# A change to a kernel

A Trainium2 kernel in Tile. Each change is traced through the code before it is run; then its result is given, and at the end why.

## The inputs

From the reference program:

~~~python
D_MODEL = 1024
BATCH = 1
SEQ = 1024
DEPTH = 1
GRID_W = 64
CTX_LEN = 256
S5_WIDTH = 512
S5_GROUP_CH = 16
S5_GROUPS = S5_WIDTH // S5_GROUP_CH
S5_STATE = 64
DT_MIN = 1e-3
DT_MAX = 1e-1
CONV_WIDTH = 512
CONV_K = 3
N_EXPERT_GROUPS = 4
EXPERTS_PER_GROUP = 8
N_EXPERTS = N_EXPERT_GROUPS * EXPERTS_PER_GROUP
EXPERT_FF = 512
TOP_K_IN_GROUP = 2
EXPERT_BLOCK = 128
IN_PROJ_WIDTH = S5_WIDTH + 3 * CONV_WIDTH + 2 * D_MODEL
ALPHA = (2.0 * DEPTH) ** 0.25
BETA = (8.0 * DEPTH) ** -0.25
LN_EPS = 1e-6
POS_BASE = 10000.0
kernel_name = 'hybrid_s5_shortconv_hmoe_prefix_block'
~~~

The reference program's inputs, by name, type and shape:

~~~text
x: float32 [1, 1024, 1024]
c: float32 [1, 1024]
ctx: float32 [1, 256, 1024]
c_ctx: float32 [1024]
w_ada: float32 [1, 1024, 6144]
b_ada: float32 [1, 6144]
w_in: float32 [1, 1024, 4096]
s5_log_dt_f: float32 [1, 32]
s5_a_re_f: float32 [1, 32, 64]
s5_a_im_f: float32 [1, 32, 64]
s5_b_re_f: float32 [1, 32, 64, 16]
s5_b_im_f: float32 [1, 32, 64, 16]
s5_c_re_f: float32 [1, 32, 16, 64]
s5_c_im_f: float32 [1, 32, 16, 64]
s5_log_dt_b: float32 [1, 32]
s5_a_re_b: float32 [1, 32, 64]
s5_a_im_b: float32 [1, 32, 64]
s5_b_re_b: float32 [1, 32, 64, 16]
s5_b_im_b: float32 [1, 32, 64, 16]
s5_c_re_b: float32 [1, 32, 16, 64]
s5_c_im_b: float32 [1, 32, 16, 64]
s5_d: float32 [1, 32, 16]
s5_w_glu_val: float32 [1, 512, 1024]
s5_w_glu_gate: float32 [1, 512, 1024]
conv_w: float32 [1, 3, 512]
conv_w_out: float32 [1, 512, 1024]
w_o: float32 [1, 1024, 1024]
ln1_g: float32 [1, 1024]
ln1_b: float32 [1, 1024]
router_w_group: float32 [1, 1024, 4]
router_b_group: float32 [1, 4]
router_w_expert: float32 [1, 1024, 32]
router_b_expert: float32 [1, 32]
exp_w_gate: float32 [1, 32, 1024, 512]
exp_w_up: float32 [1, 32, 1024, 512]
exp_w_down: float32 [1, 32, 512, 1024]
ln2_g: float32 [1, 1024]
ln2_b: float32 [1, 1024]
~~~

## The kernel

This version passes the check below. Parts that the changes do not touch are left out, as marked.

~~~python
import math
from itertools import count
from contextlib import ExitStack
import concourse.bass as bass
import concourse.tile as tile
from concourse import mybir
from concourse.masks import make_identity
from concourse._compat import with_exitstack
F32 = mybir.dt.float32
F32R = mybir.dt.float32r
BF16 = mybir.dt.bfloat16
I32 = mybir.dt.int32
AF = mybir.ActivationFunctionType
ALU = mybir.AluOpType
AX = mybir.AxisListType
PSUM = bass.MemoryType.PSUM
DRAM = bass.MemoryType.DRAM
P = 128
T = 1024
D = 1024
NT = T // P
NK = D // P
NE = 32
FF = 512
NPAIR = 16
CH = 8
NJ = T // CH
NJC = 32
ALPHA = 2.0 ** 0.25
EPS = 1e-6
SLOTS = 128
NB = 8
BIG = 128.0
HUGE = 1e30
MAGIC = 12582912.0
# ... lines 36 to 43 left out
def block_kernel(ctx: ExitStack, tc: tile.TileContext, I, out):
    nc = tc.nc
    V, S, G, PE = nc.vector, nc.scalar, nc.gpsimd, nc.tensor
    def pool(stack, name, bufs=1, **kw):
        return stack.enter_context(tc.tile_pool(name=name, bufs=bufs, reuse_waits="tile", **kw))
# ... lines 49 to 51 left out
    def dram(name, shape, dtype=F32):
        return scratch.tile(shape, dtype, tag=name, name=name)
    def sb(pl, name, shape, dtype=F32, **kw):
        return pl.tile(shape, dtype, tag=kw.pop("tag", name), name=name, **kw)
# ... lines 56 to 65 left out
    ident = sb(const, "ident", [P, P])
# ... lines 67 to 75 left out
    S.activation(sc, sc, AF.Silu)
    def split(hi, lo, src, eng=None):
        S.activation(hi, src, AF.Copy)
        (eng or V).tensor_tensor(lo, src, hi.bitcast(F32), op=ALU.subtract)
    def mm3(ps, a, b, first, last):
        PE.matmul(ps, a[0], b[0], start=first, stop=False)
        PE.matmul(ps, a[0], b[1], start=False, stop=False)
        PE.matmul(ps, a[1], b[0], start=False, stop=last)
    def warm(ps, us):
        for _ in range(round(us / 0.425)):
            PE.matmul(ps[:, 0:256], ident, ident.unsqueeze(1).to_broadcast([P, 2, P]), start=True, stop=True)
    def ln_stats(pl, src):
        st = sb(pl, "st", [P, 2, 6])
        V.bn_stats(st[:, 0, :], src[:, 0:512])
        V.bn_stats(st[:, 1, :], src[:, 512:1024])
        mv = sb(pl, "mv", [P, 2])
        V.bn_aggr(mv, st)
        ve = sb(pl, "ve", [P, 1])
        V.tensor_scalar(ve, mv[:, 1:2], EPS, None, op0=ALU.add)
        rs = sb(pl, "rs", [P, 1])
        G.tensor_tensor(rs, ve, neghalf, op=ALU.pow)
        return mv[:, 0:1], rs
# ... lines 98 to 116 left out
    MARK = object()
    def prep_small(sp, sa, sbm):
        sh = [P, 2, NPAIR]
        def t(name):
            return sb(sp, name, sh, bufs=1)
        are, aim = sa[:, 0:2, :], sa[:, 2:4, :]
# ... lines 123 to 237 left out
        def bro(ap):
            return ap.unsqueeze(3).to_broadcast([P, 2, NPAIR, 16])
# ... lines 240 to 254 left out
    GN, DN = 6, 4
    RW, XT, XN, MR = {}, {}, {}, {}
    SEQ = [0, 1, 2, ("c", 0), ("c", 1), 3, 4, 5, 6, 7]
    def load_x(x):
        if x < len(SEQ):
            k = SEQ[x]
            XT[x] = sb(lp, "xt", [P, D], bufs=4)
            ld(XT[x], I["x"][k] if type(k) is int else I["ctx"][k[1]])
    def load_g(g):
        RW["g", g] = sb(rawp, "raw", [P, 2, NK, P], bufs=GN)
        ld(RW["g", g], I["w_ada"][2 * g:2 * g + 2].rearrange("n p k c -> p n k c"))
    def load_d(d):
        RW["d", d] = sb(rawp, "rawd", [P, NK, P], bufs=DN)
        ld(RW["d", d], I["w_ada"][2 * GN + d])
    def load_u(i):
        RW["u", i] = sb(ep, "raw", [P, 2, 512], bufs=2)
        ld(RW["u", i], I["w_u"][i])
    mt_ps = sb(ps1, "mt", [P, 16, 2])
    ROW = {}
    def ada_pe(g):
        w = RW.pop(("g", g))
        pr = sb(ps1, "pu", [P, 512], bufs=2)
        for k in range(NK):
            PE.matmul(pr[0:2, 0:256], sc[:, k, :], w[:, :, k, :], start=(k == 0), stop=(k == NK - 1))
        ROW[g] = sb(rawp, "row", [2, 256], bufs=3)
        S.activation(ROW[g], pr[0:2, 0:256], AF.Copy)
        if g:
            ada_tp(g - 1)
    def ada_tp(g):
        for z in range(2):
            PE.transpose(mt_ps[:, 2 * g + z, :], ROW[g][:, z * P:(z + 1) * P], ident[0:2, 0:2])
    def ada_dve(d):
        w = RW.pop(("d", d))
        acc = sb(rawp, "acc", [P, 2, P], bufs=DN)
        for k in range(NK):
            for v in range(2):
                if k == 0:
                    V.tensor_scalar(acc[:, v], w[:, 0, :], sc[:, 0, v:v + 1], None, op0=ALU.mult)
                else:
                    V.scalar_tensor_tensor(acc[:, v], w[:, k, :], sc[:, k, v:v + 1], acc[:, v], op0=ALU.mult, op1=ALU.add)
                yield
        ACC.append(acc)
    def ada_sum(d):
        for v in range(2):
            PE.matmul(mt_ps[:, 2 * GN + d, v:v + 1], ACC[d][:, v], ones, start=True, stop=True)
    ACC = []
    PP = {}
    def pos_pe(x):
        if x < len(SEQ) and type(SEQ[x]) is int:
            PP[x] = sb(ps1, "pp", [P, 512], bufs=2)
            PE.matmul(PP[x], sel[:, SEQ[x], :], cemb, start=True, stop=True)
    def pos_pool(x):
        if x < len(SEQ) and type(SEQ[x]) is int:
            G.tensor_tensor(XT[x][:, 0:512], XT[x][:, 0:512], posr, op=ALU.add)
    def ln_a(x):
        if x >= len(SEQ):
            return
        xt = XT[x]
        if x in PP:
            V.tensor_add(xt[:, 512:1024], xt[:, 512:1024], PP.pop(x))
            ld(xs_d[SEQ[x]], xt)
        MR[x] = ln_stats(lp, xt)
    def ln_n(x):
        if x < len(SEQ):
            XN[x] = sb(lp, "xn", [P, D], bufs=3)
            V.tensor_scalar(XN[x], XT.pop(x), *MR.pop(x), op0=ALU.subtract, op1=ALU.mult)
    TM = {}
    TP = {}
    def ln_p(x):
        if x < len(SEQ):
            xn = XN.pop(x)
            for q in range(2):
                TP[x, q] = sb(ps1, "tp", [P, 4, P], bufs=3)
                if q == 0 and x in (0, 2, 5):
                    warm(TP[x, q].rearrange("p a b -> p (a b)"), (0.85, 0, 2.1, 0, 0, 1.3)[x])
                for z in range(4):
                    PE.transpose(TP[x, q][:, z, :], xn[:, (4 * q + z) * P:(4 * q + z + 1) * P], ident)
    def ln_m(x):
        if x < len(SEQ):
            which = 0 if type(SEQ[x]) is int else 1
            for q in range(2):
                pt = TP.pop((x, q))
                TM[x, q] = sb(lp, "tm", [P, 4, P], bufs=3)
                for z in range(4):
                    c = 4 * q + z
                    S.activation(TM[x, q][:, z, :], pt[:, z, :], AF.Identity,
                                 scale=modT[:, 8 + c, which:which + 1], bias=modT[:, c, which:which + 1])
    def ln_t(x):
        ln_p(x)
        ln_m(x)
    def ln_h(x, q, eng):
        if x >= len(SEQ):
            return
        k = SEQ[x]
        off = k * P if type(k) is int else CO + k[1] * P
        tm = TM.pop((x, q))
        a, b = hh[:, 4 * q:4 * q + 4, off:off + P], hl[:, 4 * q:4 * q + 4, off:off + P]
        V.tensor_copy(a, tm)
        eng.tensor_tensor(b, tm, a.bitcast(F32), op=ALU.subtract)
    wuh = sb(wup, "wuh", [P, NK, 512], F32R)
    wul = sb(wup, "wul", [P, NK, 512], F32R)
    def split_u(i, eng):
        split(wuh[:, 2 * i:2 * i + 2], wul[:, 2 * i:2 * i + 2], RW.pop(("u", i)), eng)
    def gemm_x(i, mid=None):
        pu = sb(ps1, "pu", [P, 512], bufs=2)
        if mid:
            warm(pu, 1.3)
        for k in range(NK):
            if mid and k == 4:
                mid()
            mm3(pu, (hh[:, k, i * P:(i + 1) * P], hl[:, k, i * P:(i + 1) * P]), (wuh[:, k, :], wul[:, k, :]), k == 0, k == NK - 1)
        S.activation(uj[:, :, i, :], pu.rearrange("p (g c) -> p g c", c=16), AF.Copy)
    UT, UC = {}, {}
    def ctx_gemm(m):
        pu = sb(ps1, "pu", [P, 512], bufs=2)
        for k in range(NK):
            mm3(pu[:, 0:256], (wuh[:, k, m * P:(m + 1) * P], wul[:, k, m * P:(m + 1) * P]),
                (hh[:, k, CO:T], hl[:, k, CO:T]), k == 0, k == NK - 1)
        UT[m] = sb(lp, "ut", [P, 256])
        S.activation(UT[m], pu[:, 0:256], AF.Copy)
    def ctx_t1(m):
        UC[m] = ucj[m % 2]
        for q in range(2):
            pt = sb(ps1, "tp", [P, 4, P], bufs=3)
            for z in range(4):
                s_ = 4 * q + z
                PE.transpose(pt[0:NJC, z, :], UT[m][:, s_ * NJC:(s_ + 1) * NJC], ident)
            V.tensor_copy(UC[m][:, :, 4 * q:4 * q + 4, :].rearrange("p g s c -> p s g c"),
                          pt[0:NJC].rearrange("p s (g c) -> p s g c", c=16))
    def ctx_t2(m):
        pt = sb(ps1, "tp", [P, 512], bufs=3)
        for z in range(8):
            PE.transpose(pt[:, z * NJC:(z + 1) * NJC], UC[m][:, z].rearrange("p s c -> p (s c)"), ident[0:NJC, 0:NJC])
        split(uch[:, 8 * m:8 * m + 8], ucl[:, 8 * m:8 * m + 8], pt[:, 0:256].rearrange("p (a b) -> p a b", a=8))
    UNITS = [("m", 0), ("m", 1), ("m", 2)]
# ... lines 390 to 392 left out
    COL = {"z": 0, "b": 4, "c": 8, "m": 12}
    UW, WS = {}, {}
    def load_unit(i):
        if i < len(UNITS):
            UW[i] = sb(rawq, "raw", [P, NK, P])
            ld(UW[i], I["w_r"][COL[UNITS[i][0]] + UNITS[i][1]])
    def split_unit(i, eng=G):
        if i < len(UNITS):
            WS[i] = sb(wq, "wh", [P, NK, P], F32R), sb(wq, "wl", [P, NK, P], F32R)
            split(*WS[i], UW.pop(i), eng)
    CO = T - 2 * P
    small = prep_small(lp, sa, sbm)
    def chain(*gens):
        for g in gens:
            yield from g
    def run(g):
        for _ in g:
            pass
    def weave2(*gens):
        live = list(gens)
        while live:
            for g in list(live):
                if next(g, live) is live:
                    live.remove(g)
# ... lines 417 to 437 left out
    def take(g, n):
        for _ in range(n):
            if next(g, MARK) is MARK:
                return
            yield
# ... lines 443 to 476 left out
    hl = sb(hp, "hl", [P, NK, T], F32R)
# ... lines 478 to 503 left out
        for _ in take(small, (12, 0, 1, 1, 1, 1, 1, 2, 40, 0)[x]):
# ... lines 505 to 523 left out
    def half_mm(i, n):
        pg = sb(psg, f"g{n}", [P, 512])
        wh, wl = WS[i]
        for k in range(NK):
            mm3(pg, (wh[:, k, :], wl[:, k, :]), (hh[:, k, n * 512:(n + 1) * 512], hl[:, k, n * 512:(n + 1) * 512]),
                k == 0, k == NK - 1)
        if n:
            del WS[i]
        return pg
    CV = {}
    def post(i, n, pg):
# ... lines 535 to 544 left out
        elif kind == "c":
            v = CV[m][0]
            V.tensor_mul(v[:, c], pg, v[:, c])
            if n:
# ... lines 549 to 552 left out
                L = T - P
                def edge(t_, t0):
                    return t_[:, t0 * P:(t0 + 1) * P].rearrange("p (r j) -> p r j", j=8)
# ... lines 556 to 564 left out
    DF = []
    def later(dst, src):
        DF.append((dst, src))
    def flush():
        for dst, src in DF:
            ld(dst, src)
        DF.clear()
    def half(before=(), after=()):
# ... lines 573 to 595 left out
    QN = 4
    full = [P, QN, CH, 16]
# ... lines 598 to 603 left out
        def pw(r):
            return tab[:, d, r, sl, lo:lo + CH].unsqueeze(3).to_broadcast(full)
        def mt(ap):
            return ap[:, sl].unsqueeze(2).to_broadcast(full)
# ... lines 608 to 639 left out
        rr = []
# ... lines 641 to 662 left out
            rh, rl = (sb(sk, f"r{x}{d}", [P, QN, 2, P], F32R) for x in "hl")
# ... lines 664 to 669 left out
        kh, kl = (sb(sk, f"k{x}", [32, QN, 272], F32R) for x in "hl")
# ... lines 671 to 673 left out
    def prep_m(q):
        for s in range(CH):
            ld(w_d[q][:, :, s * 16:(s + 1) * 16, 256:384].rearrange("n g c x -> (n g) c x"),
               k_d[q].rearrange("n q (h c) x -> (n q h) c x", h=2)[:, :, (8 - s) * 16:(16 - s) * 16])
        yield
    AR = {}
    def ada_to(raw, pl):
        AR["raw"], AR["pl"] = raw, pl
    BR = {}
# ... lines 683 to 687 left out
            BR[q // 2] = [sb(AR["pl"], "br", [1, 2 * P])]
# ... lines 689 to 691 left out
            acc = sb(AR["pl"], "acc", [P, P])
# ... lines 693 to 697 left out
            BR[q // 2].append(sb(AR["pl"], "mr", [1, 2 * P]))
# ... lines 699 to 710 left out
    AQ = []
    def ada_start():
        g_ = next(aq, None)
        if g_ is not None:
            AQ.append(g_)
            next(g_)
    def ada_slot(more, lag=0):
        while len(AC) > lag:
            next(AC.pop(0), None)
        if AQ:
            AC.append(AQ.pop(0))
            next(AC[-1])
        if more:
            ada_start()
    AC = []
    ada_to((rawq, "raw"), acp)
    HP = 20
    before, after = [[] for _ in range(HP + 8)], [[] for _ in range(HP + 8)]
# ... lines 729 to 755 left out
    WT, UP, VJ = {}, {}, {}
    def in_w(pr):
        if pr < NPAIR:
            WT[pr] = sb(s5w, "w", [P, 2, 2, 384], F32R, bufs=3)
            for n in range(2):
                ld(WT[pr][:, n].bitcast(F32), w_d[pr // 4][n, 2 * (pr % 4):2 * (pr % 4) + 2].rearrange("g s c -> s g c"))
    def in_a(pr, pt):
        for h in range(2):
            g = 2 * pr + h
            PE.transpose(pt[:, h * P:(h + 1) * P], uj[:, g].rearrange("p s c -> p (s c)"), ident)
        uh, ul = sb(s5w, "uh", [P, 2, P], F32R), sb(s5w, "ul", [P, 2, P], F32R)
        split(uh, ul, pt[:, 0:256].rearrange("p (a b) -> p a b", a=2))
        UP[pr] = uh, ul
    def in_b(pr):
# ... lines 770 to 788 left out
    def in_c(pr, pt):
# ... lines 790 to 792 left out
        for dr in range(4):
            PE.transpose(pv[:, dr, :], vj[:, dr].rearrange("p a b -> p (a b)"), ident)
        for dr in range(4):
            PE.transpose(pc[:, dr, :], vjc[:, dr].rearrange("p a b -> p (a b)"), ident[0:NJC, 0:NJC])
        for d in range(2):
            for src, dst, n in ((pv, vs, NJ), (pc, vc, NJC)):
                s_ = src[:, 2 * d:2 * d + 2, :]
                o_ = dst[:, 1:n + 1, :].rearrange("p j (d r q) -> p d r q j", d=2, r=2)[:, d, :, pr, :]
                if n == NJ:
# ... lines 802 to 804 left out
    def scan_step(buf, i):
        cur, new = (buf[:, i + x, :].rearrange("p (d r q) -> p d r q", d=2, r=2) for x in range(2))
        t = [sb(s5w, f"sa{d}", [P, 2, 2, NPAIR], bufs=2) for d in range(2)]
        for d in range(2):
            V.tensor_tensor(t[d], cur[:, d].unsqueeze(2).to_broadcast([P, 2, 2, NPAIR]), kc[:, d], op=ALU.mult)
        for r in range(2):
            for d in range(2):
                V.tensor_tensor(new[:, d], new[:, d], t[d][:, r], op=ALU.add)
# ... lines 813 to 820 left out
        pt = sb(pst, "t", [P, 512])
# ... lines 822 to 831 left out
    def scans():
        for i in range(NJC):
            scan_step(vc, i)
            yield
        V.tensor_copy(vs[:, 0, :], vc[:, NJC, :])
        yield
        for i in range(NJ):
            scan_step(vs, i)
            yield
    sc_ = scans()
    def steps(n):
        for _ in range(n):
            next(sc_, None)
        yield
# ... lines 846 to 856 left out
    RS = {}
    def ro_w(pr):
        if pr < NPAIR:
            for h in range(2):
                s_ = slice(64 * h, 64 * h + 64)
                for n in range(2):
                    ld(rpad[pr % 2][s_, n, :, h * P:(h + 1) * P].bitcast(F32), r_d[n, pr, s_])
    def ro_a(pr):
        if pr < NPAIR:
            sh_, sl_ = RS[pr] = sb(rp, "ssh", [P, 4, P], F32R), sb(rp, "ssl", [P, 4, P], F32R)
            for d in range(2):
                src = vs[:, 0:NJ, :].rearrange("p j (d r q) -> p d r q j", d=2, r=2)[:, d, :, pr, :]
                if d == 1:
                    src = src[:, :, ::-1]
                split(sh_[:, 2 * d:2 * d + 2], sl_[:, 2 * d:2 * d + 2], src, V if d and pr > 12 else G)
        yield
    def ro_b(pr):
        r = rpad[pr % 2]
        sh_, sl_ = RS.pop(pr)
        py = sb(pst, "t", [P, 512])[:, 0:256]
        warm(py, {0: 1.7, 9: 1.3, 12: 1.3, 13: 4.0, 15: 0.85}.get(pr, 0))
        for dr in range(4):
            mm3(py, (sh_[:, dr, :], sl_[:, dr, :]), (r[:, 0, dr, :], r[:, 1, dr, :]), dr == 0, dr == 3)
# ... lines 880 to 905 left out
    gts = ExitStack()
    gt = pool(gts, "gt", 2, side="right")
    ph4 = ExitStack()
    ga = pool(ph4, "ga", 3, side="right")
# ... lines 910 to 917 left out
    def ya_t(m):
        for q in range(2):
            pt = sb(pst, "t", [P, 4, P])
            for z in range(4):
                PE.transpose(pt[:, z, :], ys[:, m, 4 * q + z, :], ident)
            split(yh[:, m, q * 512:(q + 1) * 512], yl[:, m, q * 512:(q + 1) * 512], pt.rearrange("p a b -> p (a b)"))
    WN = ("w_cout", "w_gate", "w_val")
    GR, WG, SG, PS = {}, {}, {}, {}
    def glu_load(m, xs=(1, 2, 0)):
        for x in xs if m < NK else ():
            GR[m, x] = sb(ga, "gr", [P, 4, P])
            ld(GR[m, x], I[WN[x]][m])
    def glu_split(m, xs=(1, 2, 0), eng=V):
        for x in xs if m < NK else ():
            WG[m, x] = sb(gw if x else gw2, f"wh{x}", [P, 4, P], F32R), sb(gw if x else gw2, f"wl{x}", [P, 4, P], F32R)
            split(*WG[m, x], GR.pop((m, x)), eng)
    def vb_load(i):
        GR["v", i] = sb(ga, "gr", [P, 512])
        ld(GR["v", i], vb_d[i // 2, :, (i % 2) * 512:(i % 2 + 1) * 512])
    def vb_split(i, eng):
        m, c = i // 2, slice((i % 2) * 512, (i % 2 + 1) * 512)
        split(vh[:, m, c], vl[:, m, c], GR.pop(("v", i)), eng)
    def sig_load(m, n):
        if m < NK:
            SG[m, n] = sb(gt, "sga", [P, 512]), sb(gt, "sgb", [P, 512])
            for t_, r in zip(SG[m, n], (m, 8 + m)):
                ld(t_, sig_d[r, :, n * 512:(n + 1) * 512])
    def glu_mm(m, n, x, ks=range(4)):
        if ks[0] == 0:
            PS[m, n, x] = sb(psA, ("po", "pg")[x], [P, 512]) if x < 2 else sb(pst, "t", [P, 512])
        a, b = WG[m, x]
        rh, rl = (yh, yl) if x else (vh, vl)
        c = slice(n * 512, (n + 1) * 512)
        for k in ks:
            mm3(PS[m, n, x], (a[:, k, :], b[:, k, :]), (rh[:, k, c], rl[:, k, c]), k == 0, k == 3)
    def glu_post(m, n):
        sga, sgb = SG.pop((m, n))
        po, pg, pv = (PS.pop((m, n, x)) for x in range(3))
        sgm = sb(gt, "sgm", [P, 512])
        S.activation(sgm, pg, AF.Sigmoid)
        V.tensor_mul(sgm, sgm, sga)
        V.tensor_mul(sgb, po, sgb)
        V.tensor_mul(sga, pv, sgm)
        V.tensor_add(sga, sga, sgb)
        for z in range(4):
            split(MG[4 * n + z][:, 0, m, :], MG[4 * n + z][:, 1, m, :], sga[:, z * P:(z + 1) * P])
    VO = [0, 2, 4, 6, 1, 3, 5, 7]
    vl_ = iter(VO)
    def vb_step(i, eng):
        vb_split(VO[i], eng)
        x = next(vl_, None)
        if x is not None:
            vb_load(x)
    glu_load(0, (0,))
# ... lines 972 to 1022 left out
    MG = [sb(bigp, "raw", [P, 2, NK, P], F32R) for _ in range(NT)]
# ... lines 1024 to 1027 left out
    for m in range(NK):
# ... lines 1029 to 1033 left out
        for n in range(2):
# ... lines 1035 to 1044 left out
            if m == 4 and n == 0:
                OW = [sb(hia, "hi", [P, D]) for _ in range(3)]
# ... lines 1047 to 1055 left out
    op = pool(ph5, "wo", side="right")
    q1 = pool(ph5, "rq", side="right")
    def granule(x, dtype=F32R):
        a, b = (hip if x < NK - 3 else hia, lop) if x < NK else (hi2, lo2)
        return sb(a, "hi", [P, D], dtype), sb(b, "lo", [P, D], dtype)
# ... lines 1061 to 1065 left out
    WO = [None] * NK
    def wo_hi(i):
        WO[i] = granule(i)
        S.activation(WO[i][0], OW[i], AF.Copy)
    def wo_lo(i, eng):
        eng.tensor_tensor(WO[i][1], OW[i], WO[i][0].bitcast(F32), op=ALU.subtract)
# ... lines 1072 to 1078 left out
    psb = pool(ph5, "psb", 2, space=PSUM)
    lg = sb(q1, "lg", [P, NT, 36])
    NX = 3
    ld(xgs[0], mod_d[0].partition_broadcast(P))
    TT, X1, H2, XA_ = {}, {}, {}, {}
    def load_xa(i):
        XA_[i] = sb(gt, "sga", [P, 512]), sb(gt, "sgb", [P, 512])
        for n in range(2):
            ld(XA_[i][n], xs_d[i, :, n * 512:(n + 1) * 512])
# ... lines 1088 to 1091 left out
    bc = {}
    for n, nm in ((1, "sh2"), (2, "sc2")):
        bc[nm] = sb(op, nm, [P, D])
        ld(bc[nm], mod_d[n].partition_broadcast(P))
    V.tensor_scalar(bc["sc2"], bc["sc2"], 1.0, None, op0=ALU.add)
    rw = sb(op, "rw", [P, NK, 36])
    ld(rw, I["w_rt"])
    rb = sb(op, "rb", [P, 36])
    ld(rb, I["b_rt"].partition_broadcast(P))
    ii = sb(o2, "ht", [P, NK, P], bufs=1)[:, 0:2].rearrange("p a b -> p (a b)").bitcast(I32)
    G.iota(ii, [[1, 2 * P]], base=0, channel_multiplier=0)
    V.tensor_copy(iota, ii)
    V.tensor_copy(iotab, ii)
    i128 = sb(q1, "i128", [P, 8])
    V.tensor_scalar(i128, iota[:, 0:8], -BIG, None, op0=ALU.add)
    io8 = iota[:, 0:8]
    pid = nbm
    G.iota(pid, [[0, 1]], base=0, channel_multiplier=1)
    pidf = sb(q1, "pidf", [P, 1])
    V.tensor_copy(pidf, pid)
    lt = sb(q1, "lt", [P, P], BF16)
    V.tensor_scalar(lt, iota[:, 0:P], pidf, None, op0=ALU.is_gt)
    onb = sb(q1, "onb", [P, P], BF16)
    V.memset(onb, 1.0)
    mb = sb(q1, "mb", [P, NT, NE], BF16)
    V.tensor_scalar(vals[:, :, :, 0].rearrange("p a b -> p (a b)"), pidf.to_broadcast([P, 2 * NT]), 1.0, None, op0=ALU.add)
    V.tensor_copy(vals[:, :, :, 1], iota[:, 0:NT].unsqueeze(2).to_broadcast([P, NT, 2]))
    V.tensor_copy(vals[:, :, :, 2], iota[:, 0:2].unsqueeze(1).to_broadcast([P, NT, 2]))
    def pick(pl, i):
        rr = sb(pl, "rr", [P, 2, 6, NE], BF16, bufs=3)
        return rr, V.tensor_tensor(rr, k2[:, i].unsqueeze(2).to_broadcast([P, 2, 6, NE]),
                                   vals[:, i].unsqueeze(3).to_broadcast([P, 2, 6, NE]), op=ALU.mult)
    WB = []
    def place(pl, i, b0, rr, ps):
        oa = sb(pl, "oa", [P, 2, 2 * P], BF16, bufs=3)
        if b0:
            yield V.scalar_tensor_tensor(oa, iota.unsqueeze(1).to_broadcast([P, 2, 2 * P]), float(SLOTS * b0),
                                         rank[:, i].unsqueeze(2).to_broadcast([P, 2, 2 * P]), op0=ALU.add, op1=ALU.is_equal)
        else:
            for x in range(2):
                yield V.tensor_scalar(oa[:, x], iotab, rank[:, i, x:x + 1], None, op0=ALU.is_equal)
        if not b0:
            warm(WB[0], 0.85)
        place_pe(i, oa, rr, ps)
    def place_pe(i, oa, rr, ps):
        for x in range(2):
            for b in range(2):
                PE.matmul(ps[b], oa[:, x, b * P:(b + 1) * P], rr[:, x].rearrange("p f e -> p (f e)"),
                          start=(i == 0 and x == 0 and b == 0), stop=(i == NT - 1 and x == 1 and b == 1))
    def decode(pl, ps, out, ints):
        us = []
        for b in range(2):
            v = ps[b].rearrange("p (f e) -> p f e", f=6)
            u = sb(pl, f"u{b}", [P, 6, NE], bufs=1) if pl else sb(gt, "sgm", [P, 6, NE])
            us.append(u)
            V.tensor_copy(u[:, 0:2], v[:, 0:2])
            V.scalar_tensor_tensor(u[:, 0], u[:, 1], float(P), u[:, 0], op0=ALU.mult, op1=ALU.add)
            for dst in (out, ints)[::-1] if ints is not None else (out,):
                V.tensor_scalar(dst[:, b, :, 0], u[:, 0], -1.0, None, op0=ALU.add)
            yield
        for b, u in enumerate(us):
            V.tensor_copy(u[:, 2:6], ps[b].rearrange("p (f e) -> p f e", f=6)[:, 2:6])
            V.scalar_tensor_tensor(u[:, 2], u[:, 2], float(T), u[:, 0], op0=ALU.mult, op1=ALU.add)
            for dst in (out, ints) if ints is not None else (out,):
                V.tensor_scalar(dst[:, b, :, 1], u[:, 2], -1.0, None, op0=ALU.add)
            V.tensor_tensor(u[:, 3], u[:, 3], u[:, 4], op=ALU.add)
            V.tensor_tensor(out[:, b, :, 2], u[:, 3], u[:, 5], op=ALU.add)
    misc = sb(ps5, "misc", [P, 512])
    tabs = sb(ps5, "tabs", [P, 512])
    tabp = [tabs[:, b * 192:(b + 1) * 192] for b in range(2)]
    STOP = object()
    def route(i0, n):
        def t(name, *w):
            return sb(q1, name, [P, 4] + list(w))[:, 0:n]
        def bro(ap, w):
            return ap.to_broadcast([P, n, w])
        def first_max(src, w, mx, oh, after=()):
            io = i128[:, 0:w].unsqueeze(1).to_broadcast([P, n, w])
            tmp, idx = t(f"tmp{w}", w), t(f"idx{w}", 1)
            yield V.tensor_reduce(mx, src, axis=AX.X, op=ALU.max)
            yield V.tensor_tensor(tmp, src, bro(mx, w), op=ALU.is_equal)
            yield from after
            yield V.scalar_tensor_tensor(tmp, tmp, -BIG, io8[:, 0:w].unsqueeze(1).to_broadcast([P, n, w]), op0=ALU.mult, op1=ALU.add)
            yield V.tensor_reduce(idx, tmp, axis=AX.X, op=ALU.min)
            yield V.tensor_tensor(oh, io, bro(idx, w), op=ALU.is_equal)
# ... lines 1177 to 1180 left out
        def group_gap():
            yield V.tensor_tensor(ge, gl, bro(gm, 4), op=ALU.subtract)
            S.activation(ge, ge, AF.Exp)
        def expert_gap():
            yield V.tensor_tensor(w1[:, :, 0:1], m2, m1, op=ALU.subtract)
            S.activation(w1[:, :, 1:2], w1[:, :, 0:1], AF.Exp)
        def weights():
            yield V.memset(w1[:, :, 0:1], 1.0)
            yield V.tensor_reduce(gs, ge, axis=AX.X, op=ALU.add)
            yield V.tensor_reduce(rs, w1, axis=AX.X, op=ALU.add)
            yield V.tensor_tensor(rs, rs, gs, op=ALU.mult)
            yield V.reciprocal(rs, rs)
            yield V.tensor_tensor(w1, w1, bro(rs, 2), op=ALU.mult)
            yield V.tensor_copy(vals[:, ts, :, 3], w1)
            yield V.tensor_tensor(w2, w1, vals[:, ts, :, 3], op=ALU.subtract)
            yield V.tensor_copy(vals[:, ts, :, 4], w2)
            yield V.tensor_tensor(vals[:, ts, :, 5], w2, vals[:, ts, :, 4], op=ALU.subtract)
        pr = misc[:, 128:128 + 4 * NE].rearrange("p (n e) -> p n e", e=NE)
        def choose():
            yield from first_max(gl, 4, gm, go, group_gap())
            k2r = sb(gt, "sgm", [P, n, 2, NE])
            es4 = k2r[:, :, 0, :].rearrange("p n (g e) -> p n g e", g=4)
            es, e2 = t("es", 8), t("e2", 8)
# ... lines 1204 to 1221 left out
    def tables(i0, n):
        for i in range(i0, i0 + n):
            rr, op_ = pick(q1, i)
            yield op_
            yield from place(q1, i, 0, rr, tabp)
    def affine(dst, src, mu, rs, gain, bias, eng):
        V.scalar_tensor_tensor(dst, src, mu, gain, op0=ALU.subtract, op1=ALU.mult)
        if eng is V:
            V.scalar_tensor_tensor(dst, dst, rs, bias, op0=ALU.mult, op1=ALU.add)
        else:
            S.activation(dst, dst, AF.Copy, scale=rs)
            G.tensor_tensor(dst, dst, bias, op=ALU.add)
    def gemm_o(i, mid=()):
        mid = dict(mid)
        pm = [sb(psb, f"pm{n}", [P, 512]) for n in range(2)]
        for k, n in [(k, n) for k in range(NK) for n in range(2)] if i < NT - 1 else [(k, n) for n in range(2) for k in range(NK)]:
# ... lines 1238 to 1240 left out
            if i == k == n == 0:
                warm(pm[0], 1.3)
                PE.matmul(pm[0], a[0], b[0], start=True, stop=False)
                warm(pm[1], 1.7)
                PE.matmul(pm[0], a[0], b[1], start=False, stop=False)
                PE.matmul(pm[0], a[1], b[0], start=False, stop=False)
            else:
                mm3(pm[n], a, b, k == 0, k == NK - 1)
        return pm
    def stats(src, out, st=None, fill=()):
        if st is None:
            st = sb(o2, "st", [P, 2, 6], bufs=4)
            for n in range(2):
                V.bn_stats(st[:, n, :], src[:, n * 512:(n + 1) * 512])
                yield
        mv = sb(o2, "mv", [P, 2], bufs=4)
# ... lines 1257 to 1263 left out
        for _ in range(4):
            next(fill, None) if fill else None
        out.extend((mv[:, 0:1], rs))
    def affine_h(dst, src, mu, rs, gain, bias):
        a, b = slice(0, 640), slice(640, 1024)
        for c in (b, a):
            V.scalar_tensor_tensor(dst[:, c], src[:, c], mu, gain[:, c], op0=ALU.subtract, op1=ALU.mult)
        S.activation(dst[:, b], dst[:, b], AF.Copy, scale=rs)
        G.tensor_tensor(dst[:, b], dst[:, b], bias[:, b], op=ALU.add)
        V.scalar_tensor_tensor(dst[:, a], dst[:, a], rs, bias[:, a], op0=ALU.mult, op1=ALU.add)
# ... lines 1274 to 1283 left out
        yield from stats(tt, o, fill=fill)
# ... lines 1285 to 1288 left out
    def stage_b(i, fill=()):
        x1 = X1.pop(i)
        o = []
        yield from stats(x1, o, fill=fill)
        h2 = H2[i] = sb(o2, "h2", [P, D])
        if i < 6:
            affine(h2, x1, *o, bc["sc2"], bc["sh2"], V)
        else:
            affine_h(h2, x1, *o, bc["sc2"], bc["sh2"])
        yield
        ld(h2_d[i * P:(i + 1) * P, :], h2)
# ... lines 1300 to 1311 left out
        for _ in stats(tt, o, st, fill):
# ... lines 1313 to 1318 left out
        for _ in stats(x1, o, fill=fill):
# ... lines 1320 to 1323 left out
    HT = {}
    def stage_c1(i):
        ht = HT[i] = sb(o2, "ht", [P, NK, P], bufs=1)
        h2 = H2.pop(i)
        for q in range(2):
            pt = sb(ps5, "tp", [P, 4, P], bufs=2)
            for z in range(4):
                PE.transpose(pt[:, z, :], h2[:, (4 * q + z) * P:(4 * q + z + 1) * P], ident)
            S.activation(ht[:, 4 * q:4 * q + 4], pt, AF.Copy)
    def stage_c2(i):
        ht = HT.pop(i)
        pl = PL[i] = misc[:, 36 * (i % 3):36 * (i % 3) + 36]
        for k in range(NK):
            PE.matmul(pl, ht[:, k, :], rw[:, k, :], start=(k == 0), stop=(k == NK - 1))
    def logits(i, pl):
        V.tensor_add(lg[:, i, :], pl, rb)
        yield
    def weave(main, side, lead=0):
        for _ in range(lead):
            next(main, None)
        live = [main, side]
        while live:
            for g in list(live):
                if next(g, live) is live:
                    live.remove(g)
    POOL_LO = ()
    RAW = {}
# ... lines 1351 to 1355 left out
    XL = []
    def dma_w():
        x = next(ahead, None)
        if x is not None:
            RAW[x] = sb(bigp, "raw", [P, 2 * D])
            ld(RAW[x], I["w_exp"][seq[x[0]], x[1]])
# ... lines 1362 to 1369 left out
    GR = []
    SP = {}
    gi = count(NK)
    def first_hi(x):
        i, n = divmod(x, 2)
        GR.append(granule(x))
        S.activation(GR[x][0], RAW[0, i][:, n * D:(n + 1) * D], AF.Copy)
    def first_lo(x, eng):
        i, n = divmod(x, 2)
        eng.tensor_tensor(GR[x][1], RAW[0, i][:, n * D:(n + 1) * D], GR[x][0].bitcast(F32), op=ALU.subtract)
        SP[0, i, n] = GR[x]
    def gather(xg, e, b):
        if e < NE:
            G.indirect_dma_start(out=xg, out_offset=None, in_=h2_d,
                                 in_offset=bass.IndirectOffsetOnAxis(ap=tbi[:, b, seq[e], 0:1], axis=0),
                                 bounds_check=T - 1, oob_is_err=False)
    PM = {}
    none = iter(())
    PL = {}
    def until_stop(g):
        for x in g:
            if x is STOP:
                return
            yield x
    def run(g):
        for _ in g:
            pass
    def take_lo(xs, eng):
        for x in xs:
            first_lo(x, eng)
            if x % 2:
                del RAW[0, x // 2]
                dma_w()
    (r0, w0), (r1, w1), (r2, w2) = route(0, 4), route(4, 3), route(7, 1)
    def held_logits():
        yield from logits(6, PL[6])
# ... lines 1406 to 1428 left out
    WB.append(sb(psb, "pm0", [P, 512]))
    warm(WB[0], 1.3)
    stage_c1(6)
    stage_c2(6)
    warm(WB[0], 5.5)
    stage_ab(7, fill)
    G.memset(xgs[0], 0.0)
# ... lines 1436 to 1438 left out
    stage_c2(7)
    warm(WB[0], 0.85)
    weave2(fill, tables(0, 4))
    run(until_stop(r1))
    run(logits(7, PL[7]))
    warm(WB[0], 1.7)
    weave2(until_stop(r2), chain(r1, w1, tables(4, 3), w2))
    run(until_stop(r2))
    warm(WB[0], 0.85)
    for x in range(5, 8):
        first_hi(x)
    rr7 = pick(q1, 7)[0]
    run(r2)
    run(place(q1, 7, 0, rr7, tabp))
    dec = decode(None, tabp, tbf, tbi)
    next(dec)
    gather(xgs[0], 0, 0)
# ... lines 1456 to 1469 left out
    mo = ExitStack()
    psm = pool(mo, "psm", space=PSUM)
    xgp = pool(mo, "xg", side="right")
    ws_ = ExitStack()
    wk = pool(ws_, "wk", side="right")
    hi2, lo2 = pool(mo, "hi2", 2), pool(mo, "lo2", 2)
    xos = [sb(xgp, f"xo{i}", [P, D]) for i in range(2)]
    xgs += [sb(xgp, f"xg{i}", [P, D]) for i in range(1, NX)]
    def spl(e, i, parts=(0, 1), refill=True):
        if e >= NE:
            return
        for n in parts:
            a, b = granule(next(gi) % (NK + 2))
            split(a, b, RAW[e, i][:, n * D:(n + 1) * D], G if (i, n) in POOL_LO else V)
            SP[e, i, n] = (a, b)
        if 1 in parts:
            del RAW[e, i]
            if refill:
                dma_w()
    def piece(e, i, k, n):
        z, w = n * k // D, n * k % D
        return tuple(t_[:, w:w + n] for t_ in SP[e, i, z])
    def xhalf(xg, q, nm="x"):
        x = q if nm == "x" else 0
        xh, xl = sb(wk, f"{nm}h{x}", [P, 4, P], F32R), sb(wk, f"{nm}l{x}", [P, 4, P], F32R)
        pt = sb(psm, "tp", [P, 4, P], bufs=2)
        for z in range(4):
            PE.transpose(pt[:, z, :], xg[:, (4 * q + z) * P:(4 * q + z + 1) * P], ident)
        split(xh, xl, pt)
        return xh, xl
    def part(e, q, o, xs, ps_):
        for z in range(4):
            mm3(ps_, (xs[0][:, z, :], xs[1][:, z, :]), piece(e, 2 * q + o, z, FF), q == 0 and z == 0, q == 1 and z == 3)
    def act(pgu, nm="sg"):
        sg = sb(wk, nm, [P, FF])
        S.activation(sg, pgu[0], AF.Silu)
        V.tensor_mul(sg, sg, pgu[1])
        return sg
    def hsplit(hf, a="hh", b="hl"):
        a, b = sb(wk, a, [P, 4, P], F32R), sb(wk, b, [P, 4, P], F32R)
        pt = sb(psm, "tp", [P, 4, P], bufs=2)
        for k in range(4):
            PE.transpose(pt[:, k, :], hf[:, k * P:(k + 1) * P], ident)
        split(a, b, pt)
        return a, b
    def down(e, hs, py):
        for k in range(4):
            w = piece(e, 4 + k // 2, k % 2, D)
            for n in range(2):
                c = slice(n * 512, (n + 1) * 512)
                mm3(py[n], (hs[0][:, k, :], hs[1][:, k, :]), (w[0][:, c], w[1][:, c]), k == 0, k == 3)
    def weigh(py, e, b):
        yt = sb(wk, "yt", [P, D])
        for n in range(2):
            c = slice(n * 512, (n + 1) * 512)
            V.scalar_tensor_tensor(yt[:, c], py[n], tbf[:, b, seq[e], 2:3], g2[:, c], op0=ALU.mult, op1=ALU.mult)
        return yt
    def emit(py, e, b):
        scatter(weigh(py, e, b), e, b)
    def scatter(yt, e, b):
        G.indirect_dma_start(out=y_d, out_offset=bass.IndirectOffsetOnAxis(ap=tbi[:, b, seq[e], 1:2], axis=0),
                             in_=yt, in_offset=None, bounds_check=2 * T - 1, oob_is_err=False)
    def over(e, q, banks):
        if q == 0:
            warm(banks[0], 1.3)
        xs = xhalf(xos[e % 2], q, "o")
        for o in range(2):
            part(e, q, o, xs, banks[o])
    full = xgs[0][:, 0:NB * NE * 3].rearrange("p (b e f) -> p b e f", b=NB, e=NE)
    def more(e, wf, banks, banks2):
        sh = sb(wk, "shift", [P, NB - 2, 3])
        V.tensor_copy(tbf[:, 1, seq[e], :], full[:, 2, seq[e], :])
        V.tensor_copy(tbi[:, 1, seq[e], :], full[:, 2, seq[e], :])
        V.tensor_copy(sh[:, 0:NB - 3], full[:, 3:NB, seq[e], :])
        V.tensor_copy(full[:, 2:NB - 1, seq[e], :], sh[:, 0:NB - 3])
        gather(xos[0], e, 1)
        def tr(src, nm, n):
            o = sb(wk, nm, [P, 4, P])
            pt = sb(psm, "tp", [P, 4, P], bufs=2)
            for z in range(4):
                PE.transpose(pt[:, z, :], src[:, (4 * n + z) * P:(4 * n + z + 1) * P], ident)
            S.activation(o, pt, AF.Copy)
            return o
        for q in range(2):
            xt = tr(xos[0], "xf", q)
            for o in range(2):
                for z in range(4):
                    PE.matmul(banks[o], xt[:, z, :], wf[2 * (2 * q + o) + z // 2][:, (z % 2) * FF:(z % 2 + 1) * FF],
                              start=(q == 0 and z == 0), stop=(q == 1 and z == 3))
        ht = tr(act(banks, "so"), "xf", 0)
        for k in range(4):
            for n in range(2):
                PE.matmul(banks2[n], ht[:, k, :], wf[8 + k][:, n * 512:(n + 1) * 512],
                          start=(k == 0), stop=(k == 3))
        emit(banks2, e, 1)
    NBV = {}
    def get_nb(e):
        if e not in NBV:
            NBV[e] = load_nb(e)
        return NBV[e]
    def load_pair(e):
        return nc.values_load(nbp[0:1, e:e + 1], min_val=0, max_val=NB)
    def load_nb(e):
        return nc.values_load(nbi[0:1, seq[e]:seq[e] + 1] if type(e) is int else e[0:1, :], min_val=0, max_val=NB)
    GU = [[sb(psm, f"{x}{i}", [P, FF]) for x in "gu"] for i in range(2)]
    ybank = [sb(psm, f"y{n}", [P, 512]) for n in range(2)]
    warm(ybank[0], 4.7)
    XA = xhalf(xgs[0], 0)
    take_lo((2, 3), V)
    XB = xhalf(xgs[0], 1)
    for e in range(1, NX):
        G.memset(xgs[e], 0.0)
        gather(xgs[e], e, 0)
    for o in range(2):
        part(0, 0, o, XA, GU[0][o])
    for x in xos:
        G.memset(x, 0.0)
    take_lo((4, 5), V)
    for e in range(2):
        nb = get_nb(e)
        with tc.If(nb > 1):
            gather(xos[e], e, 1)
    take_lo((6, 7), V)
    gather(xgs[0], NX, 0)
    zt = sb(wk, "yt", [P, D])
    G.memset(zt, 0.0)
    scatter(zt, NE - 1, 0)
    nb = get_nb(0)
    with tc.If(nb > 1):
        over(0, 0, GU[1])
    spl(1, 0)
    YT = []
    def overflow(wf):
        tp = [GU[1][0][:, b * 192:(b + 1) * 192] for b in range(2)]
        for b0 in range(2, NB, 2):
            for i in range(NT):
                rr, _ = pick(wk, i)
                for _ in place(wk, i, b0, rr, tp):
                    pass
            for _ in decode(wk, tp, full[:, b0:b0 + 2], None):
                pass
        for e in range(NE):
            nb = load_nb(e)
            with tc.If(nb > 2):
                for i in range(12):
                    ld(wf[i], I["w_exp"][seq[e], i // 2, :, (i % 2) * D:(i % 2 + 1) * D])
                with tc.For_i(2, nb, 1):
                    more(e, wf, GU[0], GU[1])
    def y_load(i):
        for n, y in enumerate(YT[i]):
            ld(y, y_d[n * T + i * P:n * T + (i + 1) * P, :])
    def y_raw():
        y = sb(bigp, "raw", [P, 2, D])
        YT.append((y[:, 0], y[:, 1]))
    for e in range(NE):
        nxt = e + 1 < NE
        A, B = GU[e % 2], GU[(e + 1) % 2]
        part(e, 1, 0, XB, A[0])
        if nxt:
            XA = xhalf(xgs[(e + 1) % NX], 0)
        part(e, 1, 1, XB, A[1])
        spl(e + 1, 1)
        with tc.If(get_nb(e) > 1):
            over(e, 1, B)
            sgo = act(B, "so")
        if not nxt:
            spl(e, 4)
            spl(e, 5)
        sg = act(A)
        if nxt:
            spl(e, 4)
        if nxt:
            part(e + 1, 0, 0, XA, B[0])
        hs = hsplit(sg)
        if e + 2 < NE:
            with tc.If(get_nb(e + 2) > 1):
                gather(xos[e % 2], e + 2, 1)
        if nxt:
            spl(e, 5)
            XB = xhalf(xgs[(e + 1) % NX], 1)
            gather(xgs[(e + 1) % NX], e + 1 + NX, 0)
            part(e + 1, 0, 1, XA, B[1])
        with tc.If((load_pair(e) if nxt else get_nb(e)) > 1):
            with tc.If(get_nb(e) > 1):
                h_ = hsplit(sgo, "oh0", "ol0")
                banks = [sb(psm, "tp", [P, 512], bufs=2) for _ in range(2)]
                down(e, h_, banks)
                emit(banks, e, 1)
            if nxt:
                with tc.If(get_nb(e + 1) > 1):
                    over(e + 1, 0, A)
        if not nxt:
            down(e, hs, ybank)
            wf = sum([list(granule(next(gi) % (NK + 2), F32)) for _ in range(6)], [])
            with tc.If(load_nb(nbm) > 2):
                overflow(wf)
            for _ in range(3):
                y_raw()
            YT += [wf[2 * i:2 * i + 2] for i in range(5)]
            for i in range(NT):
                y_load(i)
            tk = sb(wk, "tk", [P, NT])
            V.scalar_tensor_tensor(tk, iota[:, 0:NT], -float(P), tbf[:, 0, seq[e], 0:1].to_broadcast([P, NT]), op0=ALU.mult, op1=ALU.add)
            oh = xgs[2]
            for i in range(NT):
                V.tensor_scalar(oh[:, i * P:(i + 1) * P], iota[:, 0:P], tk[:, i:i + 1], None, op0=ALU.is_equal)
        if nxt:
            down(e, hs, ybank)
        spl(e + 1, 2)
        spl(e + 1, 3)
        if nxt:
            emit(ybank, e, 0)
        spl(e + 2, 0)
    def y_add(i):
        if i < NT:
            for eng, c in ((G, slice(0, YC)), (V, slice(YC, D))):
                eng.tensor_tensor(YT[i][0][:, c], YT[i][0][:, c], YT[i][1][:, c], op=ALU.add)
    def y_sum(i):
        if i < NT:
            V.scalar_tensor_tensor(XL[i // 2][:, i % 2], XL[i // 2][:, i % 2], ALPHA, YT[i][0], op0=ALU.mult, op1=ALU.add)
    banks = [GU[0], GU[1], [sb(psm, "tp", [P, 512], bufs=2) for _ in range(2)], ybank]
    def y_pe(i, first):
        for n in range(2) if i < NT else ():
            c = slice(n * 512, (n + 1) * 512)
            a, b = (oh[:, i * P:(i + 1) * P], yt[:, c]) if first else (ident, XL[i // 2][:, i % 2, c])
            PE.matmul(banks[i % 4][n], a, b, start=first, stop=not first)
    YC = 640
    yt = weigh(ybank, NE - 1, 0)
# ... lines 1698 to 1704 left out
    def bias(i):
        G.tensor_tensor(YT[i][0], YT[i][0], XL[4][:, 1], op=ALU.add)
        ld(out[i], YT[i][0])
    for i in range(NT):
        ps_ = banks[i % 4]
        st = sb(wk, "st", [P, 2, 6], bufs=2)
        for n in range(2):
            V.bn_stats(st[:, n, :], ps_[n])
        mv, ve, rs = sb(wk, "mv", [P, 2], bufs=2), sb(wk, "ve", [P, 1], bufs=2), sb(wk, "rs", [P, 1], bufs=2)
        V.bn_aggr(mv, st)
        V.tensor_scalar(ve, mv[:, 1:2], EPS, None, op0=ALU.add)
# ... lines 1716 to 1736 left out
def _layout(inputs):
# ... lines 1738 to 1750 left out
    def hn(a):
        return a.reshape((NPAIR, P) + a.shape[2:]).swapaxes(0, 1)
    a = []
    for nm in ("s5_a_re", "s5_a_im"):
        a += [hn(f[f"{nm}_{d}"][0]) for d in "fb"]
    a += [hn(np.repeat(f[f"s5_log_dt_{d}"][0][:, None], 64, 1)) for d in "fb"]
    o["s5_a"] = c(np.stack(a, 1))
# ... lines 1758 to 1785 left out
def _build(nc, arrays):
    I = {n: nc.dram_tensor(f"in_{n}", a.shape, mybir.dt.from_np(a.dtype), kind="ExternalInput").ap()
         for n, a in arrays.items()}
    out = nc.dram_tensor("out_0", (NT, P, D), F32, kind="ExternalOutput").ap()
    with tile.TileContext(nc) as tc:
        block_kernel(tc, I, out)
def kernel(**inputs):
    import numpy as np
    import concourse.bacc as _bacc
    from concourse.bass_utils import run_bass_kernel_spmd as _run
    arrays = _layout(inputs)
    nc = _bacc.Bacc("TRN2", target_bir_lowering=False, num_devices=1)
    _build(nc, arrays)
    r = _run(nc, [{f"in_{n}": a for n, a in arrays.items()}], core_ids=[0])
    o = r.results[0]["out_0"]
    return np.ascontiguousarray(o.transpose(1, 0, 2)).reshape(1, T, D)
~~~

## The check

Each version is built for the chip and then run in the instruction-level simulator with its race detector on. The run must end, and the outputs must be finite and agree with the reference within bounds. A version can fail by a data race, a semaphore race, a deadlock, NaN or inf, wrong values, a read of memory that it has not written, or a refusal by the build. The simulator fills memory that was never written with NaN and refuses most reads of bytes that still belong to an earlier tile. Tile gives a tile its slot at its first write; tiles of one tag take their slots in the order in which the code first writes them, while other ready work may be reordered; a deadlock over slots is found when the kernel is built. The race detector takes semaphore waits and drains, with what follows from them, as order. Queue order serves between TensorE's matmuls and transposes, except in the row-tile case below; on another engine it does not order a compute instruction's write after an earlier compute instruction's read, whatever the distance. It also counts as data races, when nothing orders them, two engines on one PSUM bank and 32-partition quadrant, reads included; two matmuls from different row tiles of one tiling mode into one bank and quadrant; and two Pool instructions in which different Q7 cores both read or both write the same 16 partitions, the cores being counted from each operand's start partition. A wait on an engine's compute instruction covers its earlier compute instructions. Most reads of SBUF or PSUM bytes last written under another tensor's name are refused, padding included.

## Change 1, to the kernel above

~~~diff
--- before.py
+++ after.py
@@ -1118,12 +1118,12 @@
     V.tensor_copy(vals[:, :, :, 1], iota[:, 0:NT].unsqueeze(2).to_broadcast([P, NT, 2]))
     V.tensor_copy(vals[:, :, :, 2], iota[:, 0:2].unsqueeze(1).to_broadcast([P, NT, 2]))
     def pick(pl, i):
-        rr = sb(pl, "rr", [P, 2, 6, NE], BF16, bufs=3)
+        rr = sb(pl, "rr", [P, 2, 6, NE], BF16, bufs=3) if pl is q1 else pl
         return rr, V.tensor_tensor(rr, k2[:, i].unsqueeze(2).to_broadcast([P, 2, 6, NE]),
                                    vals[:, i].unsqueeze(3).to_broadcast([P, 2, 6, NE]), op=ALU.mult)
     WB = []
     def place(pl, i, b0, rr, ps):
-        oa = sb(pl, "oa", [P, 2, 2 * P], BF16, bufs=3)
+        oa = sb(pl, "oa", [P, 2, 2 * P], BF16, bufs=3) if pl is q1 else pl
         if b0:
             yield V.scalar_tensor_tensor(oa, iota.unsqueeze(1).to_broadcast([P, 2, 2 * P]), float(SLOTS * b0),
                                          rank[:, i].unsqueeze(2).to_broadcast([P, 2, 2 * P]), op0=ALU.add, op1=ALU.is_equal)
@@ -1142,7 +1142,7 @@
         us = []
         for b in range(2):
             v = ps[b].rearrange("p (f e) -> p f e", f=6)
-            u = sb(pl, f"u{b}", [P, 6, NE], bufs=1) if pl else sb(gt, "sgm", [P, 6, NE])
+            u = pl[b] if pl else sb(gt, "sgm", [P, 6, NE])
             us.append(u)
             V.tensor_copy(u[:, 0:2], v[:, 0:2])
             V.scalar_tensor_tensor(u[:, 0], u[:, 1], float(P), u[:, 0], op0=ALU.mult, op1=ALU.add)
@@ -1489,9 +1489,8 @@
     def piece(e, i, k, n):
         z, w = n * k // D, n * k % D
         return tuple(t_[:, w:w + n] for t_ in SP[e, i, z])
-    def xhalf(xg, q, nm="x"):
-        x = q if nm == "x" else 0
-        xh, xl = sb(wk, f"{nm}h{x}", [P, 4, P], F32R), sb(wk, f"{nm}l{x}", [P, 4, P], F32R)
+    def xhalf(xg, q):
+        xh, xl = sb(wk, f"xh{q}", [P, 4, P], F32R), sb(wk, f"xl{q}", [P, 4, P], F32R)
         pt = sb(psm, "tp", [P, 4, P], bufs=2)
         for z in range(4):
             PE.transpose(pt[:, z, :], xg[:, (4 * q + z) * P:(4 * q + z + 1) * P], ident)
@@ -1529,12 +1528,16 @@
     def scatter(yt, e, b):
         G.indirect_dma_start(out=y_d, out_offset=bass.IndirectOffsetOnAxis(ap=tbi[:, b, seq[e], 1:2], axis=0),
                              in_=yt, in_offset=None, bounds_check=2 * T - 1, oob_is_err=False)
+    XO = [[sb(wk, f"xo{x}{q}", [P, 4, P], F32R) for x in "hl"] for q in range(2)]
+    def over_x(e):
+        for q in range(2):
+            pt = sb(psm, "tp", [P, 4, P], bufs=2)
+            for z in range(4):
+                PE.transpose(pt[:, z, :], xos[e % 2][:, (4 * q + z) * P:(4 * q + z + 1) * P], ident)
+            split(*XO[q], pt)
     def over(e, q, banks):
-        if q == 0:
-            warm(banks[0], 1.3)
-        xs = xhalf(xos[e % 2], q, "o")
         for o in range(2):
-            part(e, q, o, xs, banks[o])
+            part(e, q, o, XO[q], banks[o])
     full = xgs[0][:, 0:NB * NE * 3].rearrange("p (b e f) -> p b e f", b=NB, e=NE)
     def more(e, wf, banks, banks2):
         sh = sb(wk, "shift", [P, NB - 2, 3])
@@ -1543,20 +1546,20 @@
         V.tensor_copy(sh[:, 0:NB - 3], full[:, 3:NB, seq[e], :])
         V.tensor_copy(full[:, 2:NB - 1, seq[e], :], sh[:, 0:NB - 3])
         gather(xos[0], e, 1)
-        def tr(src, nm, n):
-            o = sb(wk, nm, [P, 4, P])
+        def tr(src, n):
+            o = sb(wk, "oh0", [P, 4, P], F32R).bitcast(F32)
             pt = sb(psm, "tp", [P, 4, P], bufs=2)
             for z in range(4):
                 PE.transpose(pt[:, z, :], src[:, (4 * n + z) * P:(4 * n + z + 1) * P], ident)
             S.activation(o, pt, AF.Copy)
             return o
         for q in range(2):
-            xt = tr(xos[0], "xf", q)
+            xt = tr(xos[0], q)
             for o in range(2):
                 for z in range(4):
                     PE.matmul(banks[o], xt[:, z, :], wf[2 * (2 * q + o) + z // 2][:, (z % 2) * FF:(z % 2 + 1) * FF],
                               start=(q == 0 and z == 0), stop=(q == 1 and z == 3))
-        ht = tr(act(banks, "so"), "xf", 0)
+        ht = tr(act(banks, "so"), 0)
         for k in range(4):
             for n in range(2):
                 PE.matmul(banks2[n], ht[:, k, :], wf[8 + k][:, n * 512:(n + 1) * 512],
@@ -1596,17 +1599,22 @@
     scatter(zt, NE - 1, 0)
     nb = get_nb(0)
     with tc.If(nb > 1):
+        over_x(0)
         over(0, 0, GU[1])
     spl(1, 0)
     YT = []
     def overflow(wf):
         tp = [GU[1][0][:, b * 192:(b + 1) * 192] for b in range(2)]
+        cv = xos[1]
+        u6 = [cv[:, b * 192:(b + 1) * 192].rearrange("p (f e) -> p f e", f=6) for b in range(2)]
+        rr = cv[:, 384:576].bitcast(BF16).rearrange("p (x f e) -> p x f e", x=2, f=6)
+        oa = cv[:, 576:832].bitcast(BF16).rearrange("p (x s) -> p x s", x=2)
         for b0 in range(2, NB, 2):
             for i in range(NT):
-                rr, _ = pick(wk, i)
-                for _ in place(wk, i, b0, rr, tp):
+                pick(rr, i)
+                for _ in place(oa, i, b0, rr, tp):
                     pass
-            for _ in decode(wk, tp, full[:, b0:b0 + 2], None):
+            for _ in decode(u6, tp, full[:, b0:b0 + 2], None):
                 pass
         for e in range(NE):
             nb = load_nb(e)
@@ -1629,9 +1637,14 @@
             XA = xhalf(xgs[(e + 1) % NX], 0)
         part(e, 1, 1, XB, A[1])
         spl(e + 1, 1)
-        with tc.If(get_nb(e) > 1):
-            over(e, 1, B)
-            sgo = act(B, "so")
+        pair = load_pair(e) if nxt else get_nb(e)
+        with tc.If(pair > 1):
+            with tc.If(get_nb(e) > 1):
+                over(e, 1, B)
+                sgo = act(B, "so")
+            if nxt:
+                with tc.If(get_nb(e + 1) > 1):
+                    over_x(e + 1)
         if not nxt:
             spl(e, 4)
             spl(e, 5)
@@ -1649,7 +1662,7 @@
             XB = xhalf(xgs[(e + 1) % NX], 1)
             gather(xgs[(e + 1) % NX], e + 1 + NX, 0)
             part(e + 1, 0, 1, XA, B[1])
-        with tc.If((load_pair(e) if nxt else get_nb(e)) > 1):
+        with tc.If(pair > 1):
             with tc.If(get_nb(e) > 1):
                 h_ = hsplit(sgo, "oh0", "ol0")
                 banks = [sb(psm, "tp", [P, 512], bufs=2) for _ in range(2)]
~~~

### Trace

1. Hunks in order.
 - `pick`, `place`: the tile `rr` or `oa` is made only for `q1`; otherwise the argument is itself the buffer.
 - `decode`: `u = pl[b]` replaces tags `u0`, `u1`.
 - `xhalf`: loses `nm`; tags `xh0/1`, `xl0/1` stay.
 - `XO`, `over_x`, `over`: four persistent F32R tiles `xoh0, xol0, xoh1, xol1` in `wk`; transposes of both halves through PSUM tag `tp`; a `warm` is removed.
 - `more`/`tr`: tag `xf` becomes `oh0`, viewed as F32.
 - Before the loop: `over_x(0)` ahead of `over(0, 0, GU[1])`.
 - `overflow`: scratch carved from `xos[1]`.
 - Loop: `pair` is loaded once and used for two Ifs; `over_x(e + 1)` moves into the first.

2. Scratch arguments. `tables` calls `pick(q1, i)` and `place(q1, ...)`, and so does the tile 7 path, so `pl is q1` holds and those tiles are made as before. `decode(None, tabp, tbf, tbi)` has a false `pl` and takes `sgm`. `decode(u6, ...)` gets a two-element list, true, indexed by b = 0, 1. In `place`, with b0 = 2, 4, 6, only the `if b0` branch runs, writing all of `oa`. The signatures agree.

3. Shapes in `xos[1]`, a [P, 1024] F32 tile. `u6` takes columns 0:192 and 192:384, and 192 = 6·32. `rr` takes 384:576: 192 words, 384 bf16 = 2·6·32. `oa` takes 576:832: 256 words, 512 bf16 = 2·256. The ranges are disjoint and end at 832 of 1024. Starts fall at bytes 1536 and 2304, aligned for bf16. All are views of one tensor, so no read crosses to another tensor's name.

4. Is anything in the scratch read before it is written? `pick` writes all of `rr`, the `b0` branch writes all of `oa`, and `place_pe` then reads them. `decode` writes `u[:, 0:2]`, uses fields 0 and 1, then copies `u[:, 2:6]` before using fields 2 to 5. Nothing stale is consumed.

5. Does single buffering race? For i = 0 to 1, `rr` is rewritten by VectorE while matmuls of i = 0 may still read it. The buffers went from three to one, but every access is through the same tile, so Tile records matmul-read before VectorE-write and makes it wait. The same covers i = 7 to the next b0, and `u6` against `decode`. Slower, but ordered.

6. Is `xos[1]` idle at overflow? Odd e use it; the last is e = 31. Its gather is issued in trip 29 (`e + 2`), and `over_x(31)` reads it in trip 30. Trip 31 issues no gather (`if e + 2 < NE`), and its `over(31, 1, B)` reads `XO`, not `xos`. `more` gathers into `xos[0]` only. `oh` is `xgs[2]` and `full` is `xgs[0]`. So the scratch overwrites nothing still wanted in the printed lines; lines 1698 to 1704 are left out.

7. Order of `xos` accesses in the loop. Trip 0: gathers 0 and 1 were issued ahead of the loop; `over_x(0)` read `xos[0]` before it. The first If runs `over_x(1)` on `xos[1]`; then `gather(xos[0], 2, 1)`. Trip 1: `over_x(2)` reads `xos[0]`, then `gather(xos[1], 3, 1)`, after `over_x(1)` of trip 0. Trip 15: `over_x(16)` reads `xos[0]`, gathered in trip 14; then gather 17 goes to `xos[1]`, read as expert 15's rows in trip 14. Every gather follows the last reader of its buffer and precedes the next. Rows out of bounds keep finite older data or the memset zeros.

8. Can `XO` be overwritten early? In trip e, `over(e, 1, B)` reads `XO[1]` first; `over_x(e + 1)` follows, writing both halves; `over(e + 1, 0, A)` later in the trip reads `XO[0]`; trip e + 1 opens with `over(e + 1, 1, B)` reading `XO[1]`. One set suffices. The matmul-read to ScalarE and VectorE rewrite edges fall on the same tiles, so Tile orders them.

9. Can a taken branch read an unwritten `XO`? `over(e, ·)` runs under `nb(e) > 1`; `over_x(e)` ran under the same value, nested in `pair`. If `pair` were not above 1 whenever `nb(e + 1)` is, `over(e + 1, 0, A)`, under the same `pair`, would be skipped too, but `over(e + 1, 1, ...)` might not. The producer of `nbp` is left out; the kernel before already gates `over(e + 1, 0, A)` by `load_pair(e)`, and that kernel gives right values only if `nbp` covers both experts. The new second gate covers e in the same way, since `over(e, 1, B)` used to run on `nb(e)` alone while its finish was under the pair.

10. Values and registers. `get_nb(e + 1)` sits inside an If: could its load be skipped when not taken? For e = 0 it was cached by `for e in range(2)`; for e ≥ 1 by `get_nb(e + 2)` in trip e − 1, outside any body. `load_pair(e)` is emitted before both its Ifs. No line printed in the loop writes `nbp`, so the earlier load sees the same value. Live counts stay at about four: `pair` and three `nb`.

11. PSUM. `tp` has two slots, `GU` four banks, `ybank` two: eight. `over_x` makes two `tp` tiles, each drained by `split` inside its own If; XA's `tp` is drained by its own split ahead. No tile is held across, so first writes in code order do not form a cycle. `split` reads `pt` from ScalarE and then VectorE on one bank; the second needs `hi` from the first, which orders them.

12. Banks of the sums: `over(e, 0, ·)` in trip e − 1 uses `A = GU[(e − 1) % 2]`, and `over(e, 1, B)` in trip e uses `GU[(e + 1) % 2]`, the same pair. Start is at q = 0, z = 0, stop at q = 1, z = 3. `over_x` writes neither. The removed `warm` only wrote what `start=True` replaced, and no wait hung on it.

13. `tr` with `oh0`: 2048 bytes, the same shape and dtype as `hsplit`'s tile. ScalarE writes the F32 view and F32 matmuls read it. The three uses per pass of the loop rotate one slot, as `xf` did; the expert 31 `h_` tile is finished by `down` in an earlier If.

14. Space in `wk`: added 4·2048 = 8192 bytes. Removed: `xf` 2048, `rr` 3·768 = 2304, `oa` 3·1024 = 3072, `u0/u1` 2·768 = 1536; total 8960. Net 768 bytes less. `oh0`/`ol0` remain through `hsplit`.

15. Weighing. No fault follows from any step. The riskiest new access is `over_x(e + 1)` rewriting `XO` in the trip whose `over(e, 1, B)` reads `XO[1]`; it is closed by standing after that call on the same tiles, whose reads Tile waits for. The bf16 views of an F32 slice are the other novelty, and their byte counts fit. The forecast is a pass.

Verdict before the run: it passes the check (chance of passing: 86 in 100).

### Result

The version passed the check. It also gave the right result on a Trainium2 chip.

## Why change 1 passed

A near version deadlocked:

~~~text
DeadlockException: Deadlock detected!
Tile oh0_9639 (needed by I-9638, BassTileConditionalBlock from kernel.py::1666) is waiting for a slot of tag 'oh0' (without tag= or offset=, a tile's tag is its name) of pool 'wk' (bufs=1); all of that tag's slots are held by oh0_9272.
If the tiles on a line above must be live at the same time, raise bufs= for their tag or give some of them another tag.
  line 1811, in kernel: _build(nc, arrays)
  line 1803, in _build: with tile.TileContext(nc) as tc:
~~~

From that version to this one:

~~~diff
--- before.py
+++ after.py
@@ -1529,5 +1529,5 @@
         G.indirect_dma_start(out=y_d, out_offset=bass.IndirectOffsetOnAxis(ap=tbi[:, b, seq[e], 1:2], axis=0),
                              in_=yt, in_offset=None, bounds_check=2 * T - 1, oob_is_err=False)
-    XO = [[sb(wk, f"o{x}{q}", [P, 4, P], F32R) for x in "hl"] for q in range(2)]
+    XO = [[sb(wk, f"xo{x}{q}", [P, 4, P], F32R) for x in "hl"] for q in range(2)]
     def over_x(e):
         for q in range(2):
~~~

The easiest place to break is slot lifetime in pool `wk`. `XO` is created once and used until expert 31, so each of its four tiles keeps a slot for the whole loop. Its names are therefore safe only if no shorter-lived tile needs the same one-slot tag while the remaining uses of `XO` can only run behind that tile.

Here `f"xo{x}{q}"` gives `xoh0`, `xol0`, `xoh1` and `xol1`. The overflow path keeps `hsplit(sgo, "oh0", "ol0")`, and `tr` also takes `"oh0"`. The tags are disjoint.

The near version wrote `f"o{x}{q}"`, giving `oh0`, `ol0`, `oh1` and `ol1`. Its message says that `oh0_9639`, needed by a conditional block, waits for tag `oh0` of `wk` with `bufs=1`, all held by `oh0_9272`. By the last hunk's line numbers, line 1666 is the inner `with tc.If(get_nb(e) > 1):` around `hsplit(sgo, "oh0", "ol0")`, so the waiter is that call's `oh0` tile. The holder is `XO[0][0]`, the tile of that tag that the code writes first. `XO[0][0]` is not released while later `over_x` and `over` calls still use it, and those come after the waiting block in code order.

The rule comes from the message: a tile's tag is its name, and tiles live together need more slots or another tag. In the kernel before the change, `xhalf(..., "o")` shared `oh0`, but made a fresh tile at each call that died with its `part` calls.

The trace in hindsight. The forecast was right. Step 1 lists the deciding names, and steps 13 and 14 note that `oh0` and `ol0` remain for `tr` and `hsplit`, yet none tests the `XO` tags against them; step 11 closes slot cycles only for PSUM tag `tp`. The pass therefore rests on sound checks that miss the nearest risk, while step 15 names the rewriting of `XO` as riskiest. The space recount holds: 8960 bytes removed against 8192 added, 768 fewer. Step 9 rested on the left-out producer of `nbp`, and step 10 on an estimate of live registers; the passing run leaves no fault from either showing on the test's inputs.

To carry over. When short-lived tiles become one tile held across a loop, compare its generated tags, letter by letter, with every other tag in the same pool. A shared one-slot tag deadlocks if a tile inside the loop needs it and the held tile's remaining uses can only run behind that tile.
